# A change to a kernel

A Trainium2 kernel in Tile. Each change is traced through the code before it is run; then its result is given, and at the end why.

## The inputs

From the reference program:

~~~python
D_MODEL = 1024
BATCH = 1
SEQ = 512
DEPTH = 1
CHUNK = 64
N_HEADS = 8
HEAD_DIM = 64
ATTN_WIDTH = N_HEADS * HEAD_DIM
N_IDX_HEADS = 4
IDX_DIM = 64
TOPK_MAX = 256
Q_BLOCK = 128
POOL_WINDOWS = (2, 4, 8, 16)
N_POOL_GROUPS = 4
POOL_WIDTH = 512
POOL_GROUP = POOL_WIDTH // N_POOL_GROUPS
N_BRANCHES = 2
PEER_HEADS = 8
PEER_QDIM = 128
PEER_HALF = PEER_QDIM // 2
N_KEYS = 128
N_EXPERTS = N_KEYS * N_KEYS
PEER_TOPK = 16
TOKEN_BLOCK = 128
EPS = 1e-6
IN_SIZES = (ATTN_WIDTH, HEAD_DIM, HEAD_DIM, N_IDX_HEADS * IDX_DIM, IDX_DIM, N_IDX_HEADS, POOL_WIDTH, N_BRANCHES * D_MODEL)
IN_WIDTH = sum(IN_SIZES)
DEPTH_2 = 2
N_MIXERS = 2
PLE_DIM = 256
NEG_BIG = -1e30
A_HEADS = 16
A_KV_HEADS = 4
A_GROUP = A_HEADS // A_KV_HEADS
A_HEAD_DIM = D_MODEL // A_HEADS
A_WIDTH = A_HEADS * A_HEAD_DIM
A_KV_WIDTH = A_KV_HEADS * A_HEAD_DIM
A_IN = A_WIDTH + 2 * A_KV_WIDTH + A_WIDTH
WINDOW = 128
BLOCK = 128
B_HEADS = 16
B_NOPE = 64
B_ROPE = 32
B_VDIM = 64
B_WIDTH = B_HEADS * B_VDIM
def setup_inputs(seed=0):
    out = dict(first_inputs(seed))
    for name, value in second_inputs(seed + 1).items():
        if name != "x":
            out[name + "_2"] = value
    return out
def setup_inputs(seed=0):
    import zlib
    import numpy as np
    out = dict(_drawn_inputs(seed))
    spreads = {}
    factors = {'g_norm1': 4.342,
     'g_q': 8.0,
     'g_k': 8.0,
     'g_ik': 7.565,
     'g_norm2': 3.208,
     'norm_g_2': 4.573,
     'a_sink_2': 64.0,
     'b_q_norm_2': 8.0,
     'b_kv_norm_2': 8.0,
     'ple_norm_g_2': 14.509}
    for name, (base, spread) in spreads.items():
        noise = np.random.default_rng([zlib.crc32(name.encode()), seed]).standard_normal(out[name].shape)
        drawn = base * np.exp(spread * noise) if base else spread * noise
        out[name] = __import__('jax').numpy.asarray(drawn.astype(out[name].dtype))
    for name, factor in factors.items():
        out[name] = (out[name] * factor).astype(out[name].dtype)
    return out
~~~

## The kernel

This version passes the check below.

~~~python
from contextlib import ExitStack
import numpy as np
import concourse.bass as bass
import concourse.tile as tile
from concourse import mybir
from concourse._compat import with_exitstack
from concourse.masks import make_identity
FT = mybir.dt.float32
FR = mybir.dt.float32r
BF = mybir.dt.bfloat16
I32 = mybir.dt.int32
U32 = mybir.dt.uint32
AF = mybir.ActivationFunctionType
OP = mybir.AluOpType
AX = mybir.AxisListType
PSUM = bass.MemoryType.PSUM
P = 128
WB = 3
WS = 4
OT = 8
GB = 5
SPILL = 80
PACE = (60, 130, 66)
S = 512
NT = S // P
D = 1024
EPS = 1e-6
NEG = -1.0e30
MARK = -3.4028234663852886e38
LOW = -3.0e38
N_KEYS = 128
TOPK = 16
PH = 8
NSLOT = PH * TOPK
POOL_WINDOWS = (2, 4, 8, 16)
WIN = 128
A_HEADS = 16
B_HEADS = 16
B_SCALE = 96.0 ** -0.5
C_BAND = 0
C_DIST = C_BAND + 4 * 2 * P
C_WIN = C_DIST + 3 * P
C_COS = C_WIN + 3 * P
C_SIN = C_COS + NT * 16
C_J = C_SIN + NT * 16
C_N = C_J + 16
def shape_constants():
    c = np.zeros((P, C_N), np.float32)
    i = np.arange(P)
    band = np.zeros((4, 2, P, P), np.float32)
    first = np.zeros((4, P, P), np.float32)
    for g, w in enumerate(POOL_WINDOWS):
        d = i[None, :] - i[:, None]
        band[g, 0] = np.where((d >= 0) & (d < w), np.float32(1.0 / w), 0) - np.eye(P, dtype=np.float32)
        dp = d + P
        band[g, 1] = np.where((dp >= 0) & (dp < w), np.float32(1.0 / w), 0)
        cnt = np.minimum(i + 1, w).astype(np.float32)
        first[g] = np.where((d >= 0) & (d < w), (np.float32(1.0) / cnt)[None, :], 0) - np.eye(P, dtype=np.float32)
    c[:, C_BAND:C_DIST] = band.transpose(2, 0, 1, 3).reshape(P, -1)
    j = np.arange(3 * P)
    rel = (j[None, :] - P) - i[:, None]
    c[:, C_DIST:C_WIN] = np.abs(rel)
    c[:, C_WIN:C_COS] = np.where(np.abs(rel) <= WIN, 0.0, NEG)
    inv = (np.float32(10000.0) ** (-np.arange(16, dtype=np.float32) / np.float32(16))).astype(np.float32)
    ang = (np.arange(S, dtype=np.float32)[:, None] * inv[None, :]).astype(np.float32)
    cos, sin = np.cos(ang), np.sin(ang)
    c[:, C_COS:C_SIN] = cos.reshape(NT, P, 16).transpose(1, 0, 2).reshape(P, -1)
    c[:, C_SIN:C_J] = sin.reshape(NT, P, 16).transpose(1, 0, 2).reshape(P, -1)
    c[:, C_J:] = np.arange(16, dtype=np.float32)[None, :]
    rope = np.zeros((32, 2, S), np.float32)
    rope[:16, 0] = cos.T
    rope[16:, 0] = cos.T
    rope[:16, 1] = -sin.T
    rope[16:, 1] = sin.T
    rope = (rope * np.float32(B_SCALE)).astype(np.float32)
    return c, np.ascontiguousarray(first.transpose(1, 0, 2)), rope
@with_exitstack
def block_kernel(ctx: ExitStack, tc: tile.TileContext, A, out):
    nc = tc.nc
    dma = nc.sync.dma_start
    const = ctx.enter_context(tc.tile_pool(name="const", bufs=1))
    wpool = ctx.enter_context(tc.tile_pool(name="wpool", bufs=1))
    tmp = ctx.enter_context(tc.tile_pool(name="tmp", bufs=1))
    small = ctx.enter_context(tc.tile_pool(name="small", bufs=4))
    ps = ctx.enter_context(tc.tile_pool(name="ps", bufs=2, space=PSUM))
    dram = ctx.enter_context(tc.tile_pool(name="dram", bufs=1, space=bass.MemoryType.DRAM))
    def bcast(ap, n):
        return bass.AP(tensor=ap.tensor, offset=ap.offset, ap=[[0, P], [1, n]])
    c_sb = const.tile([P, 8], FT, name="c_sb")
    dma(c_sb, A["c"].rearrange("o (k p) -> p (o k)", p=P))
    x = const.tile([P, NT, D], FT, name="x")
    for t in range(NT):
        dma(x[:, t], A["x"].rearrange("b (t p) d -> p (b t) d", p=P)[:, t])
    ident = const.tile([P, P], FT, name="ident")
    make_identity(nc, ident)
    mhalf = const.tile([P, 16], FT, name="mhalf")
    nc.gpsimd.memset(mhalf, -0.5)
    def rinv(ss, n, width):
        m = small.tile([P, 16], FT, name="rv_m", tag="rv_m")
        r = small.tile([P, 16], FT, name="rv_r", tag="rv_r")
        nc.gpsimd.tensor_scalar(m[:, :n], ss, 1.0 / width, EPS, op0=OP.mult, op1=OP.add)
        nc.gpsimd.tensor_tensor(r[:, :n], m[:, :n], mhalf[:, :n], op=OP.pow)
        return r[:, :n]
    def row_r(src, width, junk):
        ss = small.tile([P, 1], FT, name="ss", tag="ss")
        nc.scalar.activation(junk[:, :width], src, AF.Square, accum_out=ss)
        return rinv(ss, 1, width)
    def to_fm(src, nk, act, t, k_at=0):
        hi, lo = act
        for k0 in range(0, nk, 4):
            n = min(4, nk - k0)
            p = ps.tile([P, 4, P], FT, name="tp", tag="tp")
            for k in range(n):
                nc.tensor.transpose(p[:, k], src[:, (k0 + k) * P:(k0 + k + 1) * P], ident)
            d = (slice(None), slice(k_at + k0, k_at + k0 + n), slice(t * P, (t + 1) * P))
            nc.scalar.activation(hi[d], p[:, :n], AF.Copy)
            nc.vector.tensor_sub(lo[d], p[:, :n], hi[d].bitcast(FT))
    def panel(W, k0, nk, n0, n, eng):
        raw = wpool.tile([P, 2, 512], FT, name="wraw", tag="wraw", bufs=WB)
        dma(raw[:, :nk, :n], W[k0 * P:(k0 + nk) * P, n0:n0 + n].rearrange("(k p) n -> p k n", p=P))
        hi = wpool.tile([P, 2, 512], FR, name="whi", tag="whi", bufs=WS)
        lo = wpool.tile([P, 2, 512], FR, name="wlo", tag="wlo", bufs=WS)
        nc.scalar.activation(hi[:, :nk, :n], raw[:, :nk, :n], AF.Copy)
        eng.tensor_sub(lo[:, :nk, :n], raw[:, :nk, :n], hi[:, :nk, :n].bitcast(FT))
        return [(hi[:, b, :n], lo[:, b, :n]) for b in range(nk)]
    def mm3(o, lh, ll, rh, rl, first, last):
        nc.tensor.matmul(o, lh, rh, start=first, stop=False)
        nc.tensor.matmul(o, lh, rl, start=False, stop=False)
        nc.tensor.matmul(o, ll, rh, start=False, stop=last)
    def linear(W, nk, n0, n, parts, product, evac, eng, by_part):
        accs, ws = {}, {}
        steps = [(k0, m) for k0 in range(0, nk, 2) for m in range(parts)]
        if by_part:
            steps.sort(key=lambda s: (s[1], s[0]))
        for k0, m in steps:
            if m not in accs:
                accs[m] = ps.tile([P, 512], FT, name="acc", tag="acc", bufs=4)
            if k0 not in ws:
                ws[k0] = panel(W, k0, min(2, nk - k0), n0, n, eng)
            for k, w in enumerate(ws[k0], k0):
                product(accs[m], m, k, w, k == 0, k == nk - 1)
            if by_part and k0 + 2 >= nk:
                evac(m, accs[m])
        if not by_part:
            for m in range(parts):
                evac(m, accs[m])
    def linear_tm(W, nk, n0, n, act, nt, evac, k_at=0, eng=nc.vector, by_part=False):
        def product(acc, t, k, w, first, last):
            s = (slice(None), k_at + k, slice(t * P, (t + 1) * P))
            mm3(acc[:, :n], act[0][s], act[1][s], w[0], w[1], first, last)
        linear(W, nk, n0, n, nt, product, lambda t, acc: evac(t, acc[:, :n]), eng, by_part)
    def linear_fm(W, nk, n0, n, act, nt, evac, k_at=0, eng=nc.vector, by_part=False):
        def product(acc, m, k, w, first, last):
            c = slice(m * P, (m + 1) * P)
            s = (slice(None), k_at + k, slice(0, nt * P))
            mm3(acc[:, :nt * P], w[0][:, c], w[1][:, c], act[0][s], act[1][s], first, last)
        linear(W, nk, n0, n, n // P, product, lambda m, acc: evac(m, acc[:, :nt * P]), eng, by_part)
    def fm_pair(pool, nk, nt):
        return (pool.tile([P, nk, nt * P], FR, name="fmh", tag="fmh"),
                pool.tile([P, nk, nt * P], FR, name="fml", tag="fml"))
    def gain(name, i, n):
        g = tmp.tile([P, D], FT, name="gain", tag="gain", bufs=2)
        dma(g[:, :n], bcast(A[name][i], n))
        return g[:, :n]
    gqk = const.tile([P, 3, 64], FT, name="gqk")
    dma(gqk[:, 0], bcast(A["g_q"][0], 64))
    dma(gqk[:, 1], bcast(A["g_k"][0], 64))
    dma(gqk[:, 2], bcast(A["g_ik"][0], 64))
    gk2 = const.tile([P, 64], FT, name="gk2")
    nc.vector.scalar_tensor_tensor(gk2, gqk[:, 0], 64.0 ** -0.5, gqk[:, 1], op0=OP.mult, op1=OP.mult)
    spool = const.tile([P, 4], FT, name="spool")
    dma(spool, A["s_pool"][0].rearrange("g d -> d g"))
    sink = const.tile([P, 16], FT, name="sink")
    dma(sink, bcast(A["a_sink_2"][0], 16))
    b1 = ExitStack()
    zp_ = b1.enter_context(tc.tile_pool(name="b1", bufs=1))
    att = b1.enter_context(tc.tile_pool(name="b1w", bufs=2))
    ada_d = dram.tile([48, P], FT, name="ada_d")
    c_b = tmp.tile([P, D], FT, name="c_b", tag="gain", bufs=2)
    dma(c_b, bcast(A["c"], D))
    vecs = zp_.tile([64, P], FT, name="vecs")
    dma(vecs[0:48], A["b_ada"][0].rearrange("(r p) -> r p", p=P))
    dma(vecs[48:56], A["g_norm1"][0].rearrange("(r p) -> r p", p=P))
    dma(vecs[56:64], A["g_norm2"][0].rearrange("(r p) -> r p", p=P))
    vcol = zp_.tile([P, 64], FT, name="vcol")
    p = ps.tile([P, 512], FT, name="tp", tag="tp")
    nc.tensor.transpose(p[:, 0:64], vecs, ident[:64, :64])
    nc.vector.tensor_copy(vcol, p[:, 0:64])
    nc.vector.tensor_scalar(vcol[:, 8:16], vcol[:, 8:16], 1.0, None, op0=OP.add)
    nc.vector.tensor_scalar(vcol[:, 32:40], vcol[:, 32:40], 1.0, None, op0=OP.add)
    def ada_piece(raw, part, k, col):
        at = part * 8 + k
        dma(raw, A["w_adaT"][at * P:(at + 1) * P])
        nc.vector.tensor_tensor_reduce(out=raw, in0=raw, in1=c_b, scale=1.0, scalar=vcol[:, at:at + 1],
                                       op0=OP.mult, op1=OP.add, accum_out=col)
    def do_ada(part, gain=False):
        col = small.tile([P, 8], FT, name="adac", tag="adac")
        for k in range(8):
            raw = wpool.tile([P, D], FT, name="wada", tag="wraw", bufs=WB)
            ada_piece(raw, part, k, col[:, k:k + 1])
        if gain:
            nc.vector.tensor_mul(col, col, vcol[:, 56:64])
        p = ps.tile([P, 512], FT, name="tp", tag="tp")
        nc.tensor.transpose(p[:8, 0:P], col, ident)
        row = small.tile([8, P], FT, name="adar", tag="adar", bufs=2)
        nc.vector.tensor_copy(row, p[:8, 0:P])
        dma(ada_d[part * 8:part * 8 + 8], row)
    def ada_row(part):
        g = tmp.tile([P, D], FT, name="gain", tag="gain", bufs=2)
        dma(g, ada_d[part * 8:part * 8 + 8].rearrange("(o k) p -> o (k p)", o=1).to_broadcast([P, D]))
        return g
    w_in = A["w_in"][0]
    act = fm_pair(zp_, 8, NT)
    zT = zp_.tile([P, 8, S], FT, name="zT", tag="gates")
    for t in range(NT):
        h = tmp.tile([P, D], FT, name="h", tag="h")
        r = row_r(x[:, t], D, h)
        nc.scalar.activation(h, x[:, t], AF.Copy, scale=r)
        for k0 in range(0, 8, 4):
            p = ps.tile([P, 4, P], FT, name="tp", tag="tp")
            for k in range(4):
                nc.tensor.transpose(p[:, k], h[:, (k0 + k) * P:(k0 + k + 1) * P], ident)
            nc.scalar.activation(zT[:, k0:k0 + 4, t * P:(t + 1) * P], p, AF.Copy)
    mod = zp_.tile([P, 8, 2], FT, name="mod")
    for k in range(8):
        for i in range(2):
            raw = zp_.tile([P, D], FT, name="wada", tag="w4", bufs=3)
            ada_piece(raw, 1 - i, k, mod[:, k, i:i + 1])
        nc.vector.tensor_mul(mod[:, k, 0:1], mod[:, k, 0:1], vcol[:, 48 + k:49 + k])
        nc.vector.tensor_scalar(zT[:, k], zT[:, k], mod[:, k, 0:1], mod[:, k, 1:2], op0=OP.mult, op1=OP.add)
        nc.scalar.activation(act[0][:, k], zT[:, k], AF.Copy)
        nc.vector.tensor_sub(act[1][:, k], zT[:, k], act[0][:, k].bitcast(FT))
    q_tm = zp_.tile([P, NT, 512], FT, name="q_tm")
    kv_tm = zp_.tile([P, NT, 452], FT, name="kv_tm")
    pool_tm = zp_.tile([P, NT, 512], FT, name="pool_tm")
    linear_tm(w_in, 8, 512, 452, act, NT, lambda t, p: nc.scalar.activation(kv_tm[:, t], p, AF.Copy))
    linear_tm(w_in, 8, 0, 512, act, NT, lambda t, p: nc.scalar.activation(q_tm[:, t], p, AF.Copy))
    qT = zp_.tile([P, 4, S], FT, name="qT")
    iqT = zp_.tile([P, 2, S], FT, name="iqT", tag="w4", bufs=3)
    kk = zp_.tile([P, 2, S], FT, name="kk", tag="w4", bufs=3)
    kT, ikT = kk[:, 0], kk[:, 1]
    iw = zp_.tile([P, NT, 4], FT, name="iw")
    for t in range(NT):
        sl = slice(t * P, (t + 1) * P)
        sq = att.tile([P, 512], FT, name="sq", tag="rel", bufs=1)
        nc.scalar.activation(sq, q_tm[:, t], AF.Square)
        ssq = small.tile([P, 16], FT, name="ssq", tag="ssq")
        nc.vector.reduce_sum(ssq[:, :8], sq.rearrange("p (h d) -> p h d", d=64), axis=AX.X)
        junk = tmp.tile([P, D], FT, name="h", tag="h")
        nc.scalar.activation(junk[:, :64], kv_tm[:, t, 0:64], AF.Square, accum_out=ssq[:, 8:9])
        nc.scalar.activation(junk[:, 64:128], kv_tm[:, t, 384:448], AF.Square, accum_out=ssq[:, 9:10])
        r = rinv(ssq[:, :10], 10, 64)
        qn = att.tile([P, 8, 64], FT, name="qn", tag="sc", bufs=3)
        nc.vector.tensor_mul(qn, q_tm[:, t].rearrange("p (h d) -> p h d", d=64),
                             r[:, 0:8, None].to_broadcast([P, 8, 64]))
        kn = att.tile([P, 2, 2, 64], FT, name="kn", tag="bias", bufs=1)
        for d in range(2):
            nc.vector.scalar_tensor_tensor(kn[:, 0, d], kv_tm[:, t, 0:64], r[:, 8:9], gk2, op0=OP.mult, op1=OP.mult)
            nc.vector.scalar_tensor_tensor(kn[:, 1, d], kv_tm[:, t, 384:448], r[:, 9:10], gqk[:, 2],
                                           op0=OP.mult, op1=OP.mult)
        p = ps.tile([P, 4, P], FT, name="tp", tag="tp")
        for k in range(2):
            nc.tensor.transpose(p[:, k], kn[:, k].rearrange("p a d -> p (a d)"), ident)
            nc.tensor.transpose(p[:, 2 + k], kv_tm[:, t, 128 + k * P:128 + (k + 1) * P], ident)
        nc.scalar.activation(kT[:, sl], p[:, 0], AF.Copy)
        nc.scalar.activation(ikT[:, sl], p[:, 1], AF.Copy)
        nc.scalar.activation(iqT[:, :, sl], p[:, 2:4], AF.Copy)
        p = ps.tile([P, 4, P], FT, name="tp", tag="tp")
        for k in range(4):
            nc.tensor.transpose(p[:, k], qn[:, 2 * k:2 * k + 2].rearrange("p a d -> p (a d)"), ident)
        nc.scalar.activation(qT[:, :, sl], p, AF.Copy)
        nc.vector.tensor_scalar(iw[:, t], kv_tm[:, t, 448:452], 1.0 / 16.0, None, op0=OP.mult)
    attn = q_tm
    for t in (1, 2, 3, 0):
        n = (t + 1) * P
        sl = slice(t * P, (t + 1) * P)
        bias = att.tile([P, S], FT, name="bias", tag="bias", bufs=1)
        if t == 0:
            nc.vector.memset(bias[:, :n], 0.0)
            nc.vector.memset(bias[0:64, 64:128], NEG)
        else:
            sc = att.tile([P, S], FT, name="sc", tag="sc", bufs=3)
            for h in range(4):
                lg = ps.tile([P, 512], FT, name="lg", tag="lg")
                b0 = (h % 2) * 64
                nc.tensor.matmul(lg[:, :n], iqT[b0:b0 + 64, h // 2, sl], ikT[b0:b0 + 64, :n], start=True, stop=True)
                rel = att.tile([P, S], FT, name="rel", tag="rel", bufs=1)
                nc.scalar.activation(rel[:, :n], lg[:, :n], AF.Relu)
                if h == 0:
                    nc.vector.tensor_scalar(sc[:, :n], rel[:, :n], iw[:, t, 0:1], 0.0, op0=OP.mult, op1=OP.add)
                else:
                    nc.vector.scalar_tensor_tensor(sc[:, :n], rel[:, :n], iw[:, t, h:h + 1], sc[:, :n],
                                                   op0=OP.mult, op1=OP.add)
            nc.vector.memset(sc[0:64, n - 64:n], LOW)
            for _ in range(16):
                m8 = small.tile([P, 8], FT, name="m8", tag="m8")
                nc.vector.max(out=m8, in_=sc[:, :n])
                nc.vector.match_replace(out=sc[:, :n], in_to_replace=m8, in_values=sc[:, :n], imm_value=MARK)
            nc.vector.tensor_scalar(bias[:, :n], sc[:, :n], MARK, NEG, op0=OP.not_equal, op1=OP.mult)
        for h in range(8):
            b0 = (h % 2) * 64
            lg = ps.tile([P, 512], FT, name="lg", tag="lg")
            nc.tensor.matmul(lg[:, :n], qT[b0:b0 + 64, h // 2, sl], kT[b0:b0 + 64, :n], start=True, stop=True)
            L = att.tile([P, S], FT, name="L")
            m = small.tile([P, 4], FT, name="m", tag="m")
            nc.vector.tensor_tensor_reduce(out=L[:, :n], in0=lg[:, :n], in1=bias[:, :n], scale=1.0, scalar=LOW,
                                           op0=OP.add, op1=OP.max, accum_out=m[:, 0:1])
            nc.vector.tensor_scalar(m[:, 1:2], m[:, 0:1], -1.0, None, op0=OP.mult)
            nc.scalar.activation(L[:, :n], L[:, :n], AF.Exp, bias=m[:, 1:2], accum_out=m[:, 2:3])
            p = ps.tile([P, 4, P], FT, name="tp", tag="tp")
            for b in range(t + 1):
                nc.tensor.transpose(p[:, b], L[:, b * P:(b + 1) * P], ident)
            pt = att.tile([P, 4, P], FT, name="pt")
            nc.scalar.activation(pt[:, :t + 1], p[:, :t + 1], AF.Copy)
            for b in range(t + 1):
                nc.tensor.matmul(lg[:, 0:64], pt[:, b], kv_tm[:, b, 64:128], start=b == 0, stop=b == t)
            nc.vector.reciprocal(m[:, 3:4], m[:, 2:3])
            nc.vector.tensor_scalar(attn[:, t, h * 64:(h + 1) * 64], lg[:, 0:64], m[:, 3:4], None, op0=OP.mult)
    linear_tm(w_in, 8, 964, 512, act, NT, lambda t, p: nc.scalar.activation(pool_tm[:, t], p, AF.Copy),
              eng=nc.gpsimd)
    gates = zp_.tile([P, NT, 2048], FT, name="gates", tag="gates")
    for j in range(4):
        linear_tm(w_in, 8, 1476 + j * 512, 512, act, NT,
                  lambda t, p, j=j: nc.scalar.activation(gates[:, t, j * 512:(j + 1) * 512], p, AF.Sigmoid),
                  eng=nc.gpsimd)
        do_ada((2, 4, 3, 5)[j], j == 1)
    band = zp_.tile([P, 4, 2, P], FT, name="band", tag="w4", bufs=3)
    dma(band.rearrange("p g c t -> p (g c t)"), A["cst"][:, C_BAND:C_DIST])
    fw = tmp.tile([P, 2, 4, P], FT, name="fw", tag="gain", bufs=2)
    first, wgrp = fw[:, 0], fw[:, 1]
    dma(first, A["first"])
    dma(wgrp, A["w_pool_grp"][0].rearrange("g c d -> c g d"))
    act2 = fm_pair(zp_, 8, NT)
    for t in range(NT):
        to_fm(attn[:, t], 4, act2, t)
    for g in range(4):
        gs = slice(g * P, (g + 1) * P)
        acc = ps.tile([P, 512], FT, name="acc", tag="acc", bufs=4)
        for t in range(NT):
            o = acc[:, t * P:(t + 1) * P]
            nc.tensor.matmul(o, pool_tm[:, t, gs], first[:, g] if t == 0 else band[:, g, 0], start=True, stop=t == 0)
            if t:
                nc.tensor.matmul(o, pool_tm[:, t - 1, gs], band[:, g, 1], start=False, stop=True)
        mx = att.tile([P, S], FT, name="mx", tag="rel", bufs=1)
        nc.vector.tensor_copy(mx, acc)
        acc2 = ps.tile([P, 512], FT, name="acc", tag="acc", bufs=4)
        nc.tensor.matmul(acc2, wgrp[:, g], mx, start=True, stop=True)
        mx2 = att.tile([P, S], FT, name="mx2", tag="sc", bufs=3)
        nc.scalar.activation(mx2, acc2, AF.Copy, scale=spool[:, g:g + 1])
        nc.scalar.activation(act2[0][:, 4 + g], mx2, AF.Copy)
        nc.vector.tensor_sub(act2[1][:, 4 + g], mx2, act2[0][:, 4 + g].bitcast(FT))
    def pooled(t, p, j):
        g = gates[:, t, D + j * 512:D + (j + 1) * 512]
        nc.vector.tensor_mul(g, g, p)
    def attended(t, p, j):
        g = gates[:, t, j * 512:(j + 1) * 512]
        nc.vector.tensor_mul(g, g, p)
        nc.gpsimd.tensor_add(g, g, gates[:, t, D + j * 512:D + (j + 1) * 512])
        to_fm(g, 4, act3, t, k_at=4 * j)
    for j in range(2):
        linear_tm(A["w_up_pool"][0], 4, j * 512, 512, act2, NT, lambda t, p, j=j: pooled(t, p, j), k_at=4)
    act3 = fm_pair(zp_, 8, NT)
    for j in range(2):
        linear_tm(A["w_up_attn"][0], 4, j * 512, 512, act2, NT, lambda t, p, j=j: attended(t, p, j))
    g1 = ada_row(2)
    def residual(t, p, j):
        tt = tmp.tile([P, 512], FT, name="res", tag="res", bufs=2)
        xs = x[:, t, j * 512:(j + 1) * 512]
        nc.vector.tensor_mul(tt, p, g1[:, j * 512:(j + 1) * 512])
        nc.gpsimd.tensor_add(xs, xs, tt)
    for j in range(2):
        linear_tm(A["w_out"][0], 8, j * 512, 512, act3, NT, lambda t, p, j=j: residual(t, p, j), by_part=j == 1)
    b1.close()
    NG = NT - 1
    TG = NG * P
    GT = 16
    HG = TG // GT
    G_d = dram.tile([HG, P, P, GT], FT, name="G_d")
    A_d = dram.tile([P, P, TG], FT, name="A_d")
    u_rows, v_rows = A["peer_u"][0], A["peer_v"][0]
    m1 = ExitStack()
    mz = m1.enter_context(tc.tile_pool(name="mz", bufs=1))
    h20 = mz.tile([P, D], FT, name="h20")
    h2T = fm_pair(mz, 8, NT)
    idx0 = mz.tile([P, NSLOT], I32, name="idx0")
    gate0 = mz.tile([P, NSLOT], FT, name="gate0")
    act0 = mz.tile([P, NSLOT], FT, name="act0")
    y = mz.tile([P, D], FT, name="y")
    m2 = ExitStack()
    rz = m2.enter_context(tc.tile_pool(name="rz", bufs=1))
    rw = m2.enter_context(tc.tile_pool(name="rw", bufs=1))
    skT = rz.tile([P, PH, N_KEYS], FT, name="skT")
    dma(skT, A["subkeysT"])
    iota_t = rz.tile([P, P, OT], BF, name="iota_t")
    nc.gpsimd.iota(iota_t, pattern=[[1, P], [0, OT]], base=0, channel_multiplier=0, allow_small_or_imprecise_dtypes=True)
    iota = rz.tile([P, TOPK], BF, name="iota")
    nc.gpsimd.iota(iota, pattern=[[1, TOPK]], base=0, channel_multiplier=0, allow_small_or_imprecise_dtypes=True)
    sc_, sh_ = ada_row(4), ada_row(3)
    for t in range(NT):
        h = h20 if t == 0 else tmp.tile([P, D], FT, name="h", tag="h")
        r = row_r(x[:, t], D, h)
        nc.vector.scalar_tensor_tensor(h, x[:, t], r, sc_, op0=OP.mult, op1=OP.mult)
        nc.vector.tensor_add(h, h, sh_)
        to_fm(h, 8, h2T, t)
    q2T = [rz.tile([P, 4, S], FT, name="q2T", tag="stage", bufs=2) for _ in range(2)]
    for j in range(2):
        linear_fm(A["w_peer_q"][0], 8, j * 512, 512, h2T, NT,
                  lambda m, p, j=j: nc.scalar.activation(q2T[j][:, m], p, AF.Copy))
    NC1, NC2 = 4 * TOPK, (TOPK - 4) * 4
    NCD = NC1 + NC2
    def route(t):
        ts = rw.tile([P, 2, PH, TOPK], FT, name="ts", bufs=2)
        ti = rw.tile([P, 2, PH, TOPK], U32, name="ti", bufs=2)
        for h0 in range(0, PH, 4):
            for hf in range(2):
                lg = ps.tile([P, 512], FT, name="lg", tag="lg")
                b0 = hf * 64
                for h in range(4):
                    nc.tensor.matmul(lg[:, h * P:(h + 1) * P], q2T[h0 // 4][b0:b0 + 64, h, t * P:(t + 1) * P],
                                     skT[b0:b0 + 64, h0 + h], start=True, stop=True)
                for h in range(4):
                    s1 = lg[:, h * P:(h + 1) * P]
                    s2 = rw.tile([P, P], FT, name="s2", bufs=2)
                    a, b = ts[:, hf, h0 + h, 0:8], ts[:, hf, h0 + h, 8:16]
                    nc.vector.max(out=a, in_=s1)
                    nc.vector.max_index(out=ti[:, hf, h0 + h, 0:8], in_max=a, in_values=s1)
                    nc.vector.match_replace(out=s2, in_to_replace=a, in_values=s1, imm_value=MARK)
                    nc.vector.max(out=b, in_=s2)
                    nc.vector.max_index(out=ti[:, hf, h0 + h, 8:16], in_max=b, in_values=s2)
        tif = rw.tile([P, 2, PH, TOPK], BF, name="tif")
        nc.vector.tensor_copy(tif, ti)
        cand = rw.tile([P, PH, NCD], FT, name="cand")
        nc.vector.tensor_add(cand[:, :, 0:NC1].rearrange("p h (a b) -> p h a b", a=4),
                             ts[:, 0, :, 0:4, None].to_broadcast([P, PH, 4, TOPK]),
                             ts[:, 1, :, None, :].to_broadcast([P, PH, 4, TOPK]))
        nc.vector.tensor_add(cand[:, :, NC1:NCD].rearrange("p h (a b) -> p h a b", b=4),
                             ts[:, 0, :, 4:TOPK, None].to_broadcast([P, PH, TOPK - 4, 4]),
                             ts[:, 1, :, None, 0:4].to_broadcast([P, PH, TOPK - 4, 4]))
        bs = rw.tile([P, PH, TOPK], FT, name="bs")
        bp = rw.tile([P, PH, TOPK], U32, name="bp")
        for h in range(PH):
            s1 = cand[:, h]
            a, b = bs[:, h, 0:8], bs[:, h, 8:16]
            nc.vector.max(out=a, in_=s1)
            nc.vector.max_index(out=bp[:, h, 0:8], in_max=a, in_values=s1)
            nc.vector.match_replace(out=s1, in_to_replace=a, in_values=s1, imm_value=MARK)
            nc.vector.max(out=b, in_=s1)
            nc.vector.max_index(out=bp[:, h, 8:16], in_max=b, in_values=s1)
        bpf = bp.rearrange("p h s -> p (h s)")
        di = rw.tile([P, 4, NSLOT], U32, name="di")
        nc.vector.tensor_scalar(di[:, 0], bpf, 4, None, op0=OP.logical_shift_right)
        nc.vector.tensor_scalar(di[:, 1], bpf, 15, None, op0=OP.bitwise_and)
        nc.vector.tensor_scalar(di[:, 2], bpf, 2, None, op0=OP.logical_shift_right)
        nc.vector.tensor_scalar(di[:, 3], bpf, 3, None, op0=OP.bitwise_and)
        df = rw.tile([P, 4, NSLOT], BF, name="df")
        nc.vector.tensor_copy(df, di)
        late = rw.tile([P, NSLOT], BF, name="late")
        nc.vector.tensor_scalar(late, df[:, 0], 4.0, None, op0=OP.is_ge)
        abf = rw.tile([P, 2, NSLOT], BF, name="abf")
        nc.vector.scalar_tensor_tensor(df[:, 2], df[:, 2], -12.0, df[:, 0], op0=OP.add, op1=OP.subtract)
        nc.vector.tensor_sub(df[:, 3], df[:, 3], df[:, 1])
        nc.vector.tensor_mul(df[:, 2:4], df[:, 2:4], late[:, None, :].to_broadcast([P, 2, NSLOT]))
        nc.vector.tensor_add(abf, df[:, 0:2], df[:, 2:4])
        ii = rw.tile([P, 2, NSLOT], FT, name="ii")
        for hf in range(2):
            eq = rw.tile([P, NSLOT, TOPK], BF, name="eq", tag="oh", bufs=2)
            nc.vector.tensor_tensor(eq, abf[:, hf, :, None].to_broadcast([P, NSLOT, TOPK]),
                                    iota[:, None, :].to_broadcast([P, NSLOT, TOPK]), op=OP.is_equal)
            eq4 = eq.rearrange("p (h s) j -> p h s j", h=PH)
            nc.vector.tensor_mul(eq4, eq4, tif[:, hf, :, None, :].to_broadcast([P, PH, TOPK, TOPK]))
            nc.vector.reduce_sum(ii[:, hf], eq, axis=AX.X)
        ge = rw.tile([P, PH, TOPK], FT, name="ge")
        nc.vector.tensor_sub(ge, bs, bs[:, :, 0:1].to_broadcast([P, PH, TOPK]))
        nc.scalar.activation(ge, ge, AF.Exp)
        gs_ = small.tile([P, 16], FT, name="gs_", tag="gs_")
        nc.vector.reduce_sum(gs_[:, :8], ge, axis=AX.X)
        nc.vector.reciprocal(gs_[:, 8:16], gs_[:, :8])
        gt = gate0 if t == 0 else rw.tile([P, NSLOT], FT, name="gate")
        nc.vector.tensor_mul(gt.rearrange("p (h s) -> p h s", h=PH), ge, gs_[:, 8:16, None].to_broadcast([P, PH, TOPK]))
        return ii, gt
    eT = rz.tile([P, 2, TG], BF, name="eT")
    gT = rz.tile([P, 3, TG], BF, name="gT")
    def route_dense(t):
        ii, gt = route(t)
        sl = slice((t - 1) * P, t * P)
        p = ps.tile([P, 4, P], FT, name="tp", tag="tp")
        nc.tensor.transpose(p[:, 0], ii[:, 0], ident)
        nc.tensor.transpose(p[:, 1], ii[:, 1], ident)
        nc.tensor.transpose(p[:, 2], gt, ident)
        nc.scalar.activation(eT[:, :, sl], p[:, 0:2], AF.Copy)
        rest = rw.tile([P, P], FT, name="rest")
        nc.scalar.activation(gT[:, 0, sl], p[:, 2], AF.Copy)
        nc.vector.tensor_sub(rest, p[:, 2], gT[:, 0, sl])
        nc.scalar.activation(gT[:, 1, sl], rest, AF.Copy)
        nc.vector.tensor_sub(gT[:, 2, sl], rest, gT[:, 1, sl])
    def gate_matrix(g):
        stage = rz.tile([P, P, GT], FT, name="stage", tag="stage", bufs=2)
        for t0 in range(0, GT, OT):
            c = slice(g * GT + t0, g * GT + t0 + OT)
            oh = rw.tile([P, 4, P, OT], BF, name="oh", tag="oh", bufs=2)
            nc.vector.tensor_tensor(oh[:, 3], iota_t, eT[:, 1, None, c].to_broadcast([P, P, OT]), op=OP.is_equal)
            nc.vector.tensor_tensor(oh[:, 0], iota_t, eT[:, 0, None, c].to_broadcast([P, P, OT]), op=OP.is_equal)
            for i in (2, 1, 0):
                nc.vector.tensor_mul(oh[:, i], oh[:, 0], gT[:, i, None, c].to_broadcast([P, P, OT]))
            for h in range(0, OT, 4):
                p = ps.tile([P, 4, P], FT, name="tp", tag="tp")
                for i in range(4):
                    for k in range(3):
                        nc.tensor.matmul(p[:, i], oh[:, 3, :, h + i], oh[:, k, :, h + i], start=k == 0, stop=k == 2)
                nc.scalar.activation(stage[:, :, t0 + h:t0 + h + 4].rearrange("p i t -> p t i"), p, AF.Copy)
        dma(G_d[g], stage)
    def split(raw, eng):
        hi = wpool.tile([P, D], FR, name="whi", tag="whi", bufs=WS)
        lo = wpool.tile([P, D], FR, name="wlo", tag="wlo", bufs=WS)
        nc.scalar.activation(hi, raw, AF.Copy)
        eng.tensor_sub(lo, raw, hi.bitcast(FT))
        return hi, lo
    def experts_in(b, av, tag, bufs, eng):
        raw = wpool.tile([P, D], FT, name="wraw", tag="wraw", bufs=WB)
        dma(raw, A["uT"][b])
        hi, lo = split(raw, eng)
        acc = ps.tile([P, 512], FT, name=tag, tag=tag, bufs=bufs)
        for k in range(8):
            c = slice(k * P, (k + 1) * P)
            mm3(acc[:, :TG], hi[:, c], lo[:, c], h2T[0][:, k, P:], h2T[1][:, k, P:], k == 0, k == 7)
        nc.scalar.activation(av, acc[:, :TG], AF.Gelu)
    gp = m1.enter_context(tc.tile_pool(name="gp", bufs=1, side="right"))
    def gather(src, s):
        g = gp.tile([P, D], FT, name="g", bufs=GB)
        tc.keep_in_program_order(nc.gpsimd.indirect_dma_start(
            out=g, out_offset=None, in_=src, in_offset=bass.IndirectOffsetOnAxis(ap=idx0[:, s:s + 1], axis=0)))
        return g
    def gathered(i):
        if i < NSLOT:
            g = gather(u_rows, i)
            nc.vector.tensor_tensor_reduce(out=g, in0=g, in1=h20, scale=1.0, scalar=0.0,
                                           op0=OP.mult, op1=OP.add, accum_out=act0[:, i:i + 1])
            if i == NSLOT - 1:
                nc.scalar.activation(act0, act0, AF.Gelu)
                nc.vector.tensor_mul(act0, act0, gate0)
            return
        s = i - NSLOT
        g = gather(v_rows, s)
        if s == 0:
            nc.vector.tensor_scalar(y, g, act0[:, 0:1], None, op0=OP.mult)
        else:
            nc.vector.scalar_tensor_tensor(y, g, act0[:, s:s + 1], y, op0=OP.mult, op1=OP.add)
    ii, _ = route(0)
    nc.vector.scalar_tensor_tensor(idx0, ii[:, 0], float(N_KEYS), ii[:, 1], op0=OP.mult, op1=OP.add)
    todo = [(route_dense, t) for t in range(1, NT)] + [(gate_matrix, g) for g in range(HG)]
    n_todo = len(todo)
    turn = 0
    for b in range(SPILL):
        while todo and len(todo) * (SPILL - 4) >= n_todo * (SPILL - 4 - b):
            f, i = todo.pop(0)
            f(i)
        av = gp.tile([P, TG], FT, name="av", bufs=2)
        experts_in(b, av, "acc", 4, nc.gpsimd)
        dma(A_d[b], av)
        while turn < PACE[0] * (b + 1) // SPILL:
            gathered(turn)
            turn += 1
    assert not todo
    m2.close()
    dz = m1.enter_context(tc.tile_pool(name="dz", bufs=2))
    ya = [ps.tile([P, 512], FT, name="acc", tag="acc", bufs=4) for _ in range(4)]
    ya += [ps.tile([P, 512], FT, name="tp", tag="tp") for _ in range(2)]
    def experts_out(b, at, gt, first, last):
        raw = wpool.tile([P, D], FT, name="wraw", tag="wraw", bufs=WB)
        paced(raw, v_rows[b * P:(b + 1) * P])
        hi, lo = split(raw, nc.vector if b < SPILL and b % 2 else nc.gpsimd)
        w = dz.tile([P, TG], FT, name="w")
        nc.vector.tensor_mul(w.rearrange("p (g t) -> p g t", g=HG), at.rearrange("p (g t) -> p g t", g=HG), gt)
        wh = dz.tile([P, TG], FR, name="wh")
        wl = dz.tile([P, TG], FR, name="wl")
        nc.scalar.activation(wh, w, AF.Copy)
        nc.vector.tensor_sub(wl, w, wh.bitcast(FT))
        for t in range(NG):
            c = slice(t * P, (t + 1) * P)
            for j in range(2):
                n = slice(j * 512, (j + 1) * 512)
                mm3(ya[t * 2 + j], wh[:, c], wl[:, c], hi[:, n], lo[:, n], first, last)
    order = list(range(SPILL, P)) + list(range(SPILL))
    ats, gts = {}, {}
    def paced(out, in_):
        tc.keep_in_program_order(dma(out, in_))
    def fetch_gates(n):
        if n < P:
            b = order[n] // 8 * 8
            if b not in gts:
                gts[b] = dz.tile([P, HG, 8, GT], FT, name="gm")
            c = slice(order[n] % 8 * HG // 8, (order[n] % 8 + 1) * HG // 8)
            paced(gts[b][:, c], G_d[c, :, b:b + 8].rearrange("g p i t -> p g i t"))
    def fetch(n):
        if n < P:
            b = order[n]
            ats[b] = dz.tile([P, TG], FT, name="am", bufs=4)
            if b < SPILL:
                paced(ats[b], A_d[b])
            else:
                experts_in(b, ats[b], "lg", 2, nc.vector)
    for n in range(8):
        fetch_gates(n)
    fetch(0)
    for n in range(P):
        fetch_gates(n + 8)
        fetch(n + 1)
        b = order[n]
        experts_out(b, ats.pop(b), gts[b // 8 * 8][:, :, b % 8], n == 0, n == P - 1)
        goal = PACE[0] + PACE[1] * (n + 1) // (P - SPILL) if b >= SPILL else \
            2 * NSLOT - PACE[2] * (SPILL - 1 - b) // SPILL
        while turn < goal:
            gathered(turn)
            turn += 1
    g2 = ada_row(5)
    for t in range(NG):
        for j in range(2):
            n = slice(j * 512, (j + 1) * 512)
            tt = tmp.tile([P, 512], FT, name="res", tag="res", bufs=2)
            nc.vector.tensor_mul(tt, ya[t * 2 + j], g2[:, n])
            nc.gpsimd.tensor_add(x[:, t + 1, n], x[:, t + 1, n], tt)
    nc.vector.tensor_mul(y, y, g2)
    nc.gpsimd.tensor_add(x[:, 0], x[:, 0], y)
    m1.close()
    b2 = ctx.enter_context(tc.tile_pool(name="b2", bufs=1))
    def normed_fm(gname, i):
        g = gain(gname, i, D)
        aT = fm_pair(b2, 8, NT)
        for t in range(NT):
            h = tmp.tile([P, D], FT, name="h", tag="h")
            r = row_r(x[:, t], D, h)
            nc.vector.scalar_tensor_tensor(h, x[:, t], r, g, op0=OP.mult, op1=OP.mult)
            to_fm(h, 8, aT, t)
        return aT
    def add_x(t, p, j):
        xs = x[:, t, j * 512:(j + 1) * 512]
        nc.vector.tensor_add(xs, xs, p)
    def out_proj(W, o_tm, z_tm):
        aT = fm_pair(b2, 8, NT)
        for t in range(NT):
            nc.vector.tensor_mul(o_tm[:, t], o_tm[:, t], z_tm[:, t])
            to_fm(o_tm[:, t], 8, aT, t)
        for j in range(2):
            linear_tm(W, 8, j * 512, 512, aT, NT, lambda t, p, j=j: add_x(t, p, j), by_part=j == 1)
    def ple(i):
        with tc.tile_pool(name=f"ple{i}", bufs=1) as pool:
            ple_in(i, pool)
    def ple_in(i, pool):
        pT = pool.tile([P, 2, S], FT, name="pT")
        dma(pT, A["pT"][i].rearrange("(k p) s -> p k s", p=P))
        pf = (pool.tile([P, 2, S], FR, name="pfh"), pool.tile([P, 2, S], FR, name="pfl"))
        nc.scalar.activation(pf[0], pT, AF.Copy)
        nc.vector.tensor_sub(pf[1], pT, pf[0].bitcast(FT))
        aT = normed_fm("ple_norm_g_2", i)
        for j in range(2):
            sg = {}
            def ev1(t, p):
                sg[t] = pool.tile([P, 512], FT, name="sg", tag="sg", bufs=4)
                nc.scalar.activation(sg[t], p, AF.Sigmoid)
            def ev2(t, p, j=j):
                nc.vector.tensor_mul(sg[t], sg[t], p)
                xs = x[:, t, j * 512:(j + 1) * 512]
                nc.gpsimd.tensor_add(xs, xs, sg[t])
            linear_tm(A["ple_w_gate_2"][i], 8, j * 512, 512, aT, NT, ev1)
            linear_tm(A["ple_w_2"][i], 2, j * 512, 512, pf, NT, ev2)
    l0 = ExitStack()
    lz = l0.enter_context(tc.tile_pool(name="l0", bufs=1))
    lw = l0.enter_context(tc.tile_pool(name="l0w", bufs=2))
    dist = lz.tile([P, 2, 3 * P], FT, name="dist")
    dma(dist.rearrange("p a n -> p (a n)"), A["cst"][:, C_DIST:C_COS])
    uT = normed_fm("norm_g_2", 0)
    Wa = A["a_w_in_2"][0]
    qA = lz.tile([P, 8, S], FT, name="qA")
    kA = lz.tile([P, 4, S], FT, name="kA")
    vA = lz.tile([P, NT, 256], FT, name="vA")
    zA = lz.tile([P, NT, D], FT, name="zA")
    oA = lz.tile([P, NT, D], FT, name="oA")
    def evac_ka(m, p):
        for a in range(2):
            for d in range(2):
                nc.scalar.activation(kA[d * 64:(d + 1) * 64, 2 * m + a], p[a * 64:(a + 1) * 64], AF.Copy, scale=0.125)
    linear_fm(Wa, 8, 1024, 256, uT, NT, evac_ka)
    linear_tm(Wa, 8, 1280, 256, uT, NT, lambda t, p: nc.scalar.activation(vA[:, t], p, AF.Copy))
    for j in range(2):
        linear_fm(Wa, 8, j * 512, 512, uT, NT,
                  lambda m, p, j=j: nc.scalar.activation(qA[:, j * 4 + m], p, AF.Copy))
    for j in range(2):
        linear_tm(Wa, 8, 1536 + j * 512, 512, uT, NT,
                  lambda t, p, j=j: nc.scalar.activation(zA[:, t, j * 512:(j + 1) * 512], p, AF.Silu))
    for h in range(A_HEADS):
        abias = lw.tile([P, 3 * P], FT, name="abias")
        nc.vector.scalar_tensor_tensor(abias, dist[:, 0], -(2.0 ** (-8.0 * (h + 1) / 16.0)), dist[:, 1],
                                       op0=OP.mult, op1=OP.add)
        b0 = (h % 2) * 64
        sm = small.tile([P, 3, NT], FT, name="sm3", tag="sm3")
        o = ps.tile([P, 512], FT, name="acc", tag="acc", bufs=4)
        for t in range(NT):
            sl = slice(t * P, (t + 1) * P)
            b_lo, b_hi = max(0, t - 1), min(NT - 1, t + 1)
            nb = b_hi - b_lo + 1
            n = nb * P
            c0 = (b_lo - (t - 1)) * P
            lg = ps.tile([P, 512], FT, name="lg", tag="lg")
            nc.tensor.matmul(lg[:, :n], qA[b0:b0 + 64, h // 2, sl], kA[b0:b0 + 64, h // 4, b_lo * P:(b_hi + 1) * P],
                             start=True, stop=True)
            L = lw.tile([P, 3 * P], FT, name="L", bufs=3)
            m = small.tile([P, 1], FT, name="m", tag="m")
            nc.vector.tensor_tensor_reduce(out=L[:, :n], in0=lg[:, :n], in1=abias[:, c0:c0 + n], scale=1.0,
                                           scalar=sink[:, h:h + 1], op0=OP.add, op1=OP.max, accum_out=m)
            nm = sm[:, 0, t:t + 1]
            nc.vector.tensor_scalar(nm, m, -1.0, None, op0=OP.mult)
            nc.scalar.activation(L[:, :n], L[:, :n], AF.Exp, bias=nm, accum_out=sm[:, 1, t:t + 1])
            p = ps.tile([P, 4, P], FT, name="tp", tag="tp")
            for b in range(nb):
                nc.tensor.transpose(p[:, b], L[:, b * P:(b + 1) * P], ident)
            pt = lw.tile([P, 3, P], FT, name="pt", bufs=3)
            nc.scalar.activation(pt[:, :nb], p[:, :nb], AF.Copy)
            for b in range(nb):
                nc.tensor.matmul(o[:, t * 64:(t + 1) * 64], pt[:, b],
                                 vA[:, b_lo + b, (h // 4) * 64:(h // 4 + 1) * 64], start=b == 0, stop=b == nb - 1)
        es = sm[:, 2]
        nc.scalar.activation(es, sm[:, 0], AF.Exp, bias=sink[:, h:h + 1])
        nc.vector.tensor_add(es, es, sm[:, 1])
        nc.vector.reciprocal(es, es)
        nc.vector.tensor_mul(oA[:, :, h * 64:(h + 1) * 64], o[:, :NT * 64].rearrange("p (t d) -> p t d", d=64),
                             es[:, :, None].to_broadcast([P, NT, 64]))
    out_proj(A["a_w_out_2"][0], oA, zA)
    l0.close()
    ple(0)
    l1 = ExitStack()
    lz = l1.enter_context(tc.tile_pool(name="l1", bufs=1))
    lw = l1.enter_context(tc.tile_pool(name="l1w", bufs=2))
    uT = normed_fm("norm_g_2", 1)
    Wb = A["b_w_in_2"][0]
    oB = lz.tile([P, NT, D], FT, name="oB")
    cq, ck = oB[:, :, 0:384], oB[:, :, 384:672]
    zB = lz.tile([P, NT, D], FT, name="zB")
    cs_ = lz.tile([P, 2, NT * 16], FT, name="cs_")
    dma(cs_.rearrange("p a n -> p (a n)"), A["cst"][:, C_COS:C_J])
    linear_tm(Wb, 8, 384, 288, uT, NT, lambda t, p: nc.scalar.activation(ck[:, t], p, AF.Copy))
    linear_tm(Wb, 8, 0, 384, uT, NT, lambda t, p: nc.scalar.activation(cq[:, t], p, AF.Copy))
    for j in range(2):
        linear_tm(Wb, 8, 672 + j * 512, 512, uT, NT,
                  lambda t, p, j=j: nc.scalar.activation(zB[:, t, j * 512:(j + 1) * 512], p, AF.Silu))
    cT = fm_pair(b2, 8, NT)
    rope = lz.tile([P, 2, S], FT, name="rope")
    krT = rope[0:32, 0]
    gq = gain("b_q_norm_2", 0, 384)
    gk = gain("b_kv_norm_2", 0, 256)
    for t in range(NT):
        sl = slice(t * P, (t + 1) * P)
        r = row_r(ck[:, t, 0:256], 256, tmp.tile([P, D], FT, name="h", tag="h"))
        nc.vector.scalar_tensor_tensor(ck[:, t, 0:256], ck[:, t, 0:256], r, gk, op0=OP.mult, op1=OP.mult)
        to_fm(ck[:, t, 0:256], 2, cT, t, k_at=3)
        cs, sn = cs_[:, 0, t * 16:t * 16 + 16], cs_[:, 1, t * 16:t * 16 + 16]
        x1, x2 = ck[:, t, 256:272], ck[:, t, 272:288]
        kr = lw.tile([P, 32], FT, name="kr")
        k2 = lw.tile([P, 32], FT, name="k2")
        nc.vector.tensor_mul(kr[:, 0:16], x1, cs)
        nc.vector.tensor_mul(kr[:, 16:32], x1, sn)
        nc.vector.tensor_mul(k2[:, 0:16], x2, sn)
        nc.vector.tensor_mul(k2[:, 16:32], x2, cs)
        nc.vector.tensor_sub(kr[:, 0:16], kr[:, 0:16], k2[:, 0:16])
        nc.vector.tensor_add(kr[:, 16:32], kr[:, 16:32], k2[:, 16:32])
        p = ps.tile([P, 4, P], FT, name="tp", tag="tp")
        nc.tensor.transpose(p[:32, 0], kr, ident)
        nc.scalar.activation(krT[:, sl], p[:32, 0], AF.Copy)
        r = row_r(cq[:, t], 384, tmp.tile([P, D], FT, name="h", tag="h"))
        nc.vector.scalar_tensor_tensor(cq[:, t], cq[:, t], r, gq, op0=OP.mult, op1=OP.mult)
        to_fm(cq[:, t], 3, cT, t)
    vB = lz.tile([P, NT, D], FT, name="vB")
    dma(rope[64:96], A["rope"])
    dma(rope[96:128], A["rope"])
    for j in range(2):
        linear_tm(A["b_w_v"][0], 2, j * 512, 512, cT, NT,
                  lambda t, p, j=j: nc.vector.tensor_copy(vB[:, t, j * 512:(j + 1) * 512], p), k_at=3)
    def evac_k(kB, m, p):
        for a in range(2):
            nc.scalar.activation(kB[0:64, 2 * m + a], p[a * 64:(a + 1) * 64], AF.Copy)
    def evac_q(qB, m, p):
        nc.scalar.activation(qB[0:64, m], p[0:64], AF.Copy, scale=B_SCALE)
        t1 = lw.tile([P, S], FT, name="t1", bufs=1)
        nc.vector.tensor_mul(t1[64:96], p[64:96], rope[64:96, 0])
        nc.vector.tensor_mul(qB[64:96, m], p[96:128], rope[96:128, 1])
        nc.gpsimd.tensor_add(qB[64:96, m], qB[64:96, m], t1[64:96])
    for j in range(4):
        kB = lw.tile([96, 4, S], FT, name="kB")
        qB = lw.tile([96, 4, S], FT, name="qB")
        for m in range(4):
            nc.gpsimd.tensor_copy(kB[64:96, m], krT)
        linear_fm(A["b_w_k"][0], 2, j * 256, 256, cT, NT, lambda m, p: evac_k(kB, m, p), k_at=3)
        linear_fm(A["b_w_q"][0], 3, j * 512, 512, cT, NT, lambda m, p: evac_q(qB, m, p))
        for m in range(4):
            h = 4 * j + m
            sm = small.tile([P, 2, NT], FT, name="sm2", tag="sm2")
            o = ps.tile([P, 512], FT, name="acc", tag="acc", bufs=4)
            for t in range(NT):
                lg = ps.tile([P, 512], FT, name="lg", tag="lg")
                nc.tensor.matmul(lg, qB[:, m, t * P:(t + 1) * P], kB[:, m], start=True, stop=True)
                nm = small.tile([P, 1], FT, name="nm1", tag="nm1")
                nc.vector.tensor_reduce(nm, lg, axis=AX.X, op=OP.max, negate=True)
                L = lw.tile([P, S], FT, name="L")
                nc.scalar.activation(L, lg, AF.Exp, bias=nm, accum_out=sm[:, 0, t:t + 1])
                p = ps.tile([P, 4, P], FT, name="tp", tag="tp")
                for b in range(NT):
                    nc.tensor.transpose(p[:, b], L[:, b * P:(b + 1) * P], ident)
                pt = lw.tile([P, 4, P], FT, name="pt")
                nc.vector.tensor_copy(pt, p)
                for b in range(NT):
                    nc.tensor.matmul(o[:, t * 64:(t + 1) * 64], pt[:, b], vB[:, b, h * 64:(h + 1) * 64],
                                     start=b == 0, stop=b == NT - 1)
            nc.vector.reciprocal(sm[:, 1], sm[:, 0])
            nc.vector.tensor_mul(oB[:, :, h * 64:(h + 1) * 64], o[:, :NT * 64].rearrange("p (t d) -> p t d", d=64),
                                 sm[:, 1, :, None].to_broadcast([P, NT, 64]))
    out_proj(A["b_w_out_2"][0], oB, zB)
    l1.close()
    ple(1)
    g = gain("final_norm_g_2", 0, D)
    for t in range(NT):
        h = tmp.tile([P, D], FT, name="h", tag="h")
        r = row_r(x[:, t], D, h)
        nc.vector.scalar_tensor_tensor(h, x[:, t], r, g, op0=OP.mult, op1=OP.mult)
        dma(out.rearrange("b (t p) d -> p (b t) d", p=P)[:, t], h)
def laid_out(inputs):
    f = {n: np.asarray(v) for n, v in inputs.items()}
    a = {n: f[n] for n in (
        "x", "c", "b_ada", "g_norm1", "w_in", "g_q", "g_k", "g_ik", "w_pool_grp", "s_pool", "w_up_attn",
        "w_up_pool", "w_out", "g_norm2", "w_peer_q", "peer_u", "peer_v", "norm_g_2", "a_w_in_2", "a_sink_2",
        "a_w_out_2", "b_w_in_2", "b_q_norm_2", "b_kv_norm_2", "b_w_out_2", "ple_w_2", "ple_norm_g_2",
        "ple_w_gate_2", "final_norm_g_2")}
    a["w_adaT"] = f["w_ada"][0].T
    a["uT"] = f["peer_u"][0].reshape(P, P, 8, P).transpose(0, 3, 2, 1).reshape(P, P, D)
    sk = f["peer_subkeys"][0]
    a["subkeysT"] = sk.transpose(1, 3, 0, 2).reshape(P, PH, N_KEYS)
    a["pT"] = f["p_2"][:, 0].transpose(0, 2, 1)
    wq = f["b_w_qb_2"].reshape(1, 384, B_HEADS, 96)
    a["b_w_q"] = np.concatenate([wq, wq[..., 80:96], wq[..., 64:80]], axis=-1).reshape(1, 384, B_HEADS * 128)
    wk = f["b_w_kvb_2"].reshape(1, 256, B_HEADS, 128)
    a["b_w_k"] = wk[..., :64].reshape(1, 256, B_HEADS * 64)
    a["b_w_v"] = wk[..., 64:].reshape(1, 256, B_HEADS * 64)
    a["cst"], a["first"], a["rope"] = shape_constants()
    return a
def kernel(**inputs):
    import concourse.bacc as _bacc
    from concourse.bass_utils import run_bass_kernel_spmd as _run
    nc = _bacc.Bacc("TRN2", target_bir_lowering=False, num_devices=1)
    arrays, aps = {}, {}
    for name, a in laid_out(inputs).items():
        a = np.ascontiguousarray(a)
        arrays[f"in_{name}_dram"] = a
        aps[name] = nc.dram_tensor(f"in_{name}_dram", a.shape, mybir.dt.from_np(a.dtype), kind="ExternalInput").ap()
    aps["final_norm_g_2"] = aps["final_norm_g_2"].rearrange("(o d) -> o d", o=1)
    o = nc.dram_tensor("out_0_dram", (1, S, D), FT, kind="ExternalOutput").ap()
    with tile.TileContext(nc) as tc:
        block_kernel(tc, aps, o)
    r = _run(nc, [arrays], core_ids=[0])
    return r.results[0]["out_0_dram"]
~~~

## The check

Each version is built for the chip and then run in the instruction-level simulator with its race detector on. The run must end, and the outputs must be finite and agree with the reference within bounds. A version can fail by a data race, a semaphore race, a deadlock, NaN or inf, wrong values, a read of memory that it has not written, or a refusal by the build. The simulator fills memory that was never written with NaN and refuses most reads of bytes that still belong to an earlier tile. Tile gives a tile its slot at its first write; tiles of one tag take their slots in the order in which the code first writes them, while other ready work may be reordered; a deadlock over slots is found when the kernel is built.

## Change 1, to the kernel above

~~~diff
--- before.py
+++ after.py
@@ -584,12 +584,12 @@
     ats, gts = {}, {}
     def paced(out, in_):
         tc.keep_in_program_order(dma(out, in_))
-    def fetch_gates(n):
-        if n < P:
-            b = order[n] // 8 * 8
-            if b not in gts:
+    def fetch_gates(n, part):
+        if n < P // 8:
+            b = order[n * 8]
+            if part == 0:
                 gts[b] = dz.tile([P, HG, 8, GT], FT, name="gm")
-            c = slice(order[n] % 8 * HG // 8, (order[n] % 8 + 1) * HG // 8)
+            c = slice(part * HG // 4, (part + 1) * HG // 4)
             paced(gts[b][:, c], G_d[c, :, b:b + 8].rearrange("g p i t -> p g i t"))
     def fetch(n):
         if n < P:
@@ -599,11 +599,12 @@
                 paced(ats[b], A_d[b])
             else:
                 experts_in(b, ats[b], "lg", 2, nc.vector)
-    for n in range(8):
-        fetch_gates(n)
+    for part in range(4):
+        fetch_gates(0, part)
     fetch(0)
     for n in range(P):
-        fetch_gates(n + 8)
+        if 2 <= n % 8 < 6:
+            fetch_gates(n // 8 + 1, n % 8 - 2)
         fetch(n + 1)
         b = order[n]
         experts_out(b, ats.pop(b), gts[b // 8 * 8][:, :, b % 8], n == 0, n == P - 1)
~~~

### Trace

1. Hunks in order.
 - Hunk 1 alters `fetch_gates`. It now takes a block number `n` and a `part`, guards on `n < P // 8`, takes `b = order[n * 8]`, creates the `gm` tile (pool `dz`, bufs 2) only when `part == 0`, and copies `HG // 4` groups instead of `HG // 8`.
 - Hunk 2a replaces the prologue of eight calls with four calls `fetch_gates(0, part)`.
 - Hunk 2b replaces the per-iteration `fetch_gates(n + 8)` with a call only when `2 <= n % 8 < 6`, with arguments `n // 8 + 1` and `n % 8 - 2`.
 - No PSUM bank, shape or hand-written semaphore is touched. The DMAs still go through `paced`, on the sync queue.

2. Is `b` always a multiple of 8 that matches the reader's key? `order` is 80..127 followed by 0..79.
 - n=0 gives `order[0]` = 80, n=1 gives 88, and n=5 gives `order[40]` = 120.
 - n=6 gives `order[48]` = 0, n=7 gives 8, and n=15 gives `order[120]` = 72.
 - The switch falls at position 48, itself a multiple of 8, so no block of eight positions straddles it.
 - The reader uses `gts[b // 8 * 8][:, :, b % 8]`. Positions 0..7 give key 80, positions 40..47 give key 120, and positions 120..127 give key 72. Keys match, and each is created once.

3. Do the parts cover the tile? `TG` = 3*128 = 384 and `GT` = 16, so `HG` = 24.
 - `slice(part * HG // 4, (part + 1) * HG // 4)` gives 0:6, 6:12, 12:18 and 18:24. All 24 groups are written with no overlap.
 - The old form wrote 3 groups for each of eight residues, the same union. `G_d` has 24 groups in its first axis, so 18:24 is in bounds; `b:b + 8` reaches at most 128 for b=120.

4. Are the access patterns of the larger DMA legal?
 - The destination `gts[b][:, c]` is [128, 6, 8, 16], contiguous along each partition: 6*128 floats.
 - The source `G_d[c, :, b:b + 8]` rearranged to `p g i t` has partition step 128*16 = 2048 elements, group step 128*128*16, and a contiguous run of 8*16 = 128 floats (512 B).
 - Only the count of groups grew, from 3 to 6. The SBUF side walks partitions in dim 0 alone, as the Trainium skill's DMA page demands.
 - With 128 partitions over 16 engines each engine gets 8*6 = 48 runs plus a completion, far below the 65,535 limit. Neither side casts, so the sync queue may issue it.

5. Walk the loop for first trips.
 - The prologue writes all four parts of block 80 before `fetch(0)`.
 - n=0 and n=1 fetch no gates. `experts_out` reads `gts[80]`, which exists and has been written in full.
 - n=2 calls `fetch_gates(1, 0)`, which makes `gts[88]` and writes groups 0:6. n=3, 4 and 5 write 6:12, 12:18 and 18:24. n=6 and 7 fetch none.
 - n=8 reads `gts[88]` with `b % 8` = 0. Its last part was traced at n=5, three trips earlier, so the read-after-write is seen by the tile's access history and closes with a wait.

6. Middle trip, around the switch.
 - n=42..45 call block 6 with parts 0..3, creating `gts[0]`. At n=48, `order[48]` = 0 and the reader takes `gts[0]`.
 - At n=47 `fetch(48)` also changes from `experts_in` to `paced(ats[0], A_d[0])`. That line is unchanged and does not use `gts`.

7. Last trips.
 - n=114..117 call block 15, b=72, and complete it. n=120..127 read it.
 - n=122..125 call block 16, and `16 < P // 8` is false, so nothing is created or indexed. `order[128]` is never evaluated, because `b = order[n * 8]` sits inside the guard.

8. Does the two-slot rotation of `gm` hold?
 - Block k+1 takes the slot of block k-1. Its first write is at n = 8k+2. The last reader of block k-1 is the `tensor_mul` into `w` at n = 8k-1, already traced.
 - For k=1, `gts[96]` is first written at n=10, and `gts[80]` was last read at n=7. The release depends only on earlier instructions.
 - Formerly the first write was at n = 8k, also after 8k-1, so the new point is looser. `gts` holds Python references to old tiles, but no line reads key 80 after n=7, so no stale read arises.

9. Can the program-ordered sync queue lock up on that slot?
 - At n=10 the queue of paced DMAs reaches part 0 of block 96. It may wait for the `w` multiply of n=7.
 - That multiply needs `ats` of position 7 (an `experts_in` result, traced at n=6), `gts[80]`, and a `w` slot freed by the split and subtraction of n=5. Each precedes the waiting DMA in the code.
 - The `wraw` loads of `experts_in` are not paced, but their order within the tag is that of the code: `fetch(n + 1)` before `experts_out(n)`. The gate DMA takes no `wraw` slot, so moving it adds no edge from an earlier load to a later one.
 - The `am` tiles (bufs 4) keep their order too. No cycle shows.

10. Does the DRAM side stay ordered? Every `dma(G_d[g], stage)` comes from `gate_matrix`, popped from `todo` before `assert not todo`. The prologue's reads are traced after these, on a tile of the `dram` pool whose history is tracked. Each of the four reads touches six `G_d[g]` slabs and must wait for six writes, which is dependency bookkeeping of the same kind as with three.

11. Are other callers left with the old signature? `fetch_gates` appears only in the prologue and the loop, both changed. The name `part` is also a parameter of `ada_piece` and `do_ada`, but those are separate scopes, and `ada_row(5)` passes its own. `P // 8` is an integer, 16.

12. Space: one `gm` tile is still 24*8*16*4 = 12288 bytes per partition, twice, as before. Nothing grows.

13. Weighing. The riskiest access is the first write to a recycled `gm` slot at n = 8k+2; it is closed by the last read `gts[b // 8 * 8][:, :, b % 8]` at n = 8k-1 coming earlier in the code. Completeness is closed by the slice ending at 24 for part 3, issued at n = 8k+5. The values copied are the same bytes as before, so the forecast is that this version ends cleanly and agrees with the reference.

Verdict before the run: it passes the check (chance of passing: 95 in 100).

### Result

The version passed the check.

## Why change 1 passed

A near version read memory that it had not written, or went out of bounds:

~~~text
RuntimeError: Attempt to read data for sbuf tensor gm_8819 (id: 1084) accessed memory that's potentially conflicting with
  - stage_8327 (line 498, id: 1035)
~~~

From that version to this one:

~~~diff
--- before.py
+++ after.py
@@ -20,5 +20,4 @@
 OT = 8
 GB = 5
-AHEAD = 5
 SPILL = 80
 PACE = (60, 130, 66)
@@ -586,10 +585,10 @@
     def paced(out, in_):
         tc.keep_in_program_order(dma(out, in_))
-    def fetch_gates(n):
-        if n < P:
-            b = order[n] // 8 * 8
-            if b not in gts:
+    def fetch_gates(n, part):
+        if n < P // 8:
+            b = order[n * 8]
+            if part == 0:
                 gts[b] = dz.tile([P, HG, 8, GT], FT, name="gm")
-            c = slice(order[n] % 8 * HG // 8, (order[n] % 8 + 1) * HG // 8)
+            c = slice(part * HG // 4, (part + 1) * HG // 4)
             paced(gts[b][:, c], G_d[c, :, b:b + 8].rearrange("g p i t -> p g i t"))
     def fetch(n):
@@ -601,9 +600,10 @@
             else:
                 experts_in(b, ats[b], "lg", 2, nc.vector)
-    for n in range(AHEAD):
-        fetch_gates(n)
+    for part in range(4):
+        fetch_gates(0, part)
     fetch(0)
     for n in range(P):
-        fetch_gates(n + AHEAD)
+        if 2 <= n % 8 < 6:
+            fetch_gates(n // 8 + 1, n % 8 - 2)
         fetch(n + 1)
         b = order[n]
~~~

The exposed place is the read `gts[b // 8 * 8][:, :, b % 8]`. Each trip takes one expert column but all `HG` = 24 groups, so every part must be written before the block's first trip. The prologue's `for part in range(4)` writes 0:6, 6:12, 12:18 and 18:24 of block 80. Later blocks are filled at n = 8k+2 to 8k+5, ahead of the first read at 8k+8.

The near version issued one slice per call, picked by the residue of the position, so its lead `AHEAD` also set how many slices were written before a block's first trip. With `AHEAD = 5` its prologue wrote five slices of 3, groups 0 to 14. At n = 0 it added 15 to 17, then `experts_out` read all 24, so groups 18 to 23 were unwritten. At that lead each later block also lacks its last two slices on its first trip.

The message names `gm_8819` as the tensor read and `stage_8327` as the conflicting one. `stage` lived in pool `rz`, released by `m2.close()`. `dz` opens right after, so the unfilled part still belonged to the old tile. That it was block 80 is likely; the message prints no indices.

The deciding rule, the simulator refuses most reads of a tile's bytes that still belong to an earlier tile, comes from the check's statement and the message.

On a chip. No chip run of this version is shown, and a pass in the simulator leaves that open.

The trace in hindsight. The forecast was right. Steps 3 and 5 decided it: four slices of six groups make 24, block 80 is whole before `fetch(0)`, and block 88 is complete at n = 5 before its read at n = 8. Step 8's slot reuse also recounts correctly, with `gts[96]` first written at n = 10 after the last read of `gts[80]` at n = 7. Step 9 closed the slot question with "No cycle shows", partly by reasoning about the builder's ordering; the build and run settle that no deadlock arises. The trace never said outright that each trip reads all 24 groups, which is why completeness matters on the first trip.

To carry over. When a prefetch is cut into parts or its lead is changed, compare the slice one consumer trip reads with the parts written before the first such trip, in the prologue and in a steady block.
